# A change to a kernel

A Trainium2 kernel in raw Bass. Each change is traced through the code before it is run; then its result is given, and at the end why.

## The inputs

From the reference program:

~~~python
D_MODEL = 1024
BATCH = 1
SEQ = 512
DEPTH = 1
HEAD_DIM = 64
ROPE_THETA = 10000.0
RMS_EPS = 1e-6
NEG_INF = -1e30
Q_BLOCK = 64
A_HEADS = 8
IDX_HEADS = 8
IDX_DIM = 32
DSA_TOPK_MAX = 256
B_HEADS = 8
B_KV_HEADS = 2
B_GROUP = B_HEADS // B_KV_HEADS
CMP_LEN = 32
CMP_STRIDE = 16
CMP_HIDDEN = 128
SLC_LEN = 64
SLC_TOPN = 16
WINDOW = 512
N_GROUPS = 4
EXPERTS_PER_GROUP = 8
N_EXPERTS = N_GROUPS * EXPERTS_PER_GROUP
TOP_K_INNER = 2
D_EXPERT = 256
MOE_BLOCK = 256
IN_SPLITS = (A_HEADS * HEAD_DIM, HEAD_DIM, HEAD_DIM, IDX_HEADS * IDX_DIM, IDX_DIM, IDX_HEADS,
             B_HEADS * HEAD_DIM, 6 * B_KV_HEADS * HEAD_DIM, 3 * B_HEADS, D_MODEL, D_MODEL)
IN_WIDTH = sum(IN_SPLITS)
SPLIT_POINTS = tuple(int(v) for v in np.cumsum(IN_SPLITS)[:-1])
DEPTH_2 = 2
MIX_WIDTH = D_MODEL
ATT_WIDTH = MIX_WIDTH // 2
FOURIER_WIDTH = MIX_WIDTH - ATT_WIDTH
N_HEADS = 8
HEAD_DIM_2 = ATT_WIDTH // (2 * N_HEADS)
V_HEAD_DIM = 2 * HEAD_DIM_2
N_FGROUPS = 4
Q_BLOCK_2 = 128
def setup_inputs(seed=0):
    out = dict(first_inputs(seed))
    for name, value in second_inputs(seed + 1).items():
        if name != "x":
            out[name + "_2"] = value
    return out
def setup_inputs(seed=0):
    import zlib
    import numpy as np
    out = dict(_drawn_inputs(seed))
    spreads = {}
    factors = {'pe_k': 8.0,
     'b_group': 8.0,
     'b_expert': 8.0,
     'norm_final': 2.699,
     'ln_in_g_2': 5.126,
     'ln_in_b_2': 3.022,
     'subln_g_2': 38.45,
     'b_f_2': 34.529,
     'ln1_g_2': 3.953,
     'ln1_b_2': 3.587,
     'ln2_g_2': 3.871,
     'ln2_b_2': 10.131}
    for name, (base, spread) in spreads.items():
        noise = np.random.default_rng([zlib.crc32(name.encode()), seed]).standard_normal(out[name].shape)
        drawn = base * np.exp(spread * noise) if base else spread * noise
        out[name] = jnp.asarray(drawn.astype(out[name].dtype))
    for name, factor in factors.items():
        out[name] = (out[name] * factor).astype(out[name].dtype)
    return out
~~~

## The kernel

This version passes the check below. Parts that the changes do not touch are left out, as marked.

~~~python
from contextlib import ExitStack
import math
import numpy as np
import concourse.bass as bass
from concourse import mybir
F32 = mybir.dt.float32
F32R = mybir.dt.float32r
I32 = mybir.dt.int32
U32 = mybir.dt.uint32
ALU = mybir.AluOpType
ACT = mybir.ActivationFunctionType
AX = mybir.AxisListType.X
P = 128
S = 512
D = 1024
NT = S // P
# ... lines 17 to 22 left out
NOROW = 2048
ALPHA = (2.0 * 2) ** 0.25
SC32 = 32.0 ** -0.5
# ... lines 26 to 31 stand in the diff
    def __init__(self, nc):
        self.nc, self.n = nc, 0
        self.base = (nc.sbuf_base + 63) // 64 * 64
        self.size = (nc.sbuf_usable_end - self.base) // 32 * 8
        self.pos = 0
    def place(self, dt, *dims):
        n = int(np.prod(dims))
        if dt == F32R and n >= 128:
            self.line()
# ... lines 41 to 43 left out
        assert self.pos <= self.size, (self.pos, self.size)
# ... lines 45 to 50 left out
    def line(self):
        while (self.base + 4 * self.pos - LINE_AT) % LINE:
            self.pos += 8
    def f(self, *dims):
        return self.place(F32, *dims)
    def r(self, *dims):
        return self.place(F32R, *dims)
class Chain:
    def __init__(self, e, sem, n=0):
        self.e, self.sem, self.n = e, sem, n
# ... lines 61 to 70 left out
def weight_chunks(io):
    chunks, at, twins = [], {}, {}
    def add(name, w, kt, ks, cols, cw, rows="(k p) n -> p k n"):
# ... lines 74 to 91 left out
    for l in range(2):
# ... lines 93 to 106 left out
        for src in DN_FROM:
            for c in range(6):
                n = min(2, 11 - 2 * c)
                if isinstance(src, int):
                    chunks.append((io["sums"][l][src][:, 2 * c:2 * c + n, :], n, 512))
                else:
                    k, f = 11 * src[0] + 2 * c, 512 * src[1]
                    chunks.append((wd[:, k:k + n, f:f + 512], n, 512))
    return chunks, at, twins
# ... lines 116 to 118 left out
def raw_places(n, first, end):
    loads, place, held, landed = [], [], {}, {}
    i = 0
    while i < n:
        cells = PAIRS[(i - first) // 2 % len(PAIRS)] if first <= i < end else SINGLES[i % RAW]
        loads.append((i, cells, max((held[c] for c in cells if c in held), default=None)))
        landed[cells[0]] = landed.get(cells[0], 0) + 1
        for c in cells:
            held[c] = i
# ... lines 128 to 142 stand in the diff
    return place, before
def build_program(nc, io):
    with ExitStack() as ctx:
        sems = {}
        goes_on = {
# ... lines 148 to 150 left out
            "wr": ("w1k", 16), "sg": ("w1k", 48), "br": ("w1v", 16), "c1": ("w1v", 48), "x": ("invf", 16), "gD": ("invf", 32), "tr_hp": ("const", 8),
            "lp": ("w2", 48), "out": ("x0", 32),
            "m_s": ("at_s", 96), "m_m": ("at_m", 96), "m_x": ("at_x", 96), "m_r": ("at_r", 48), "m_t": ("at_t", 96), "m_h": ("at_h", 48),
            "m_l": ("at_l", 48), "m_pv": ("at_pv", 48), "tr_v": ("at_p", 96), "tr_h1": ("aq_dup", 5), "jb_mm": ("aq_tr", 13),
# ... lines 155 to 174 left out
        def sem(name):
            name = goes_on.get(name, (name,))[0]
            if name not in sems:
                sems[name] = ctx.enter_context(nc.semaphore("s_" + name))
            return sems[name]
        def at(name, n=0):
            return sem(name), goes_on.get(name, (name, 0))[1] + n
        M = Memory(nc)
        ti = M.place(I32, 96)
        bank = [ctx.enter_context(nc.psum_tensor(f"b{i}", [P, 512], F32)) for i in range(8)]
        H2 = nc.dram_tensor("s_h2", [S, D], F32).ap()
        GT = nc.dram_tensor("s_gt", [16, P, S], F32).ap()
        Y2 = nc.dram_tensor("s_y2", [2 * S, D], F32).ap()
        WS = [[nc.dram_tensor(f"s_ws{l}{n}", [P, 11, 512], F32).ap() for n in range(4)] for l in range(2)]
# ... lines 189 to 195 stand in the diff
            goes_on[m] = (a, ATT[a] + 16 * landed[cell])
        for name, cell in (("ws_in0", 4), ("ws_in1", 6), ("ws_in2", 8), ("ws_in3", 10), ("ws_add", 12), ("ws_out", 14)):
            goes_on[name] = (f"w_raw{cell}", 16 * landed[cell])
        def halved_by(i):
            assert i not in WHOLE
            return i + 1 if i < CH["up0"] else i + 1 - len(WHOLE)
# ... lines 202 to 209 left out
        whi = [M.r(1024) for _ in range(HL)]
        wlo = [M.r(1024) for _ in range(HL)]
# ... lines 212 to 234 left out
        M.pos = HT1
# ... lines 236 to 257 left out
        M.pos = KQ
        KS = [M.f(512) for _ in range(3)]
        QS = [M.f(512) for _ in range(2)]
        M.pos = HT1
        QS.append(M.f(512))
        sm = M.f(3, 8)
        M.pos = TM1
# ... lines 265 to 269 left out
        M.pos = OAB
        OA = (M.r(4, 512), M.r(4, 512))
        OB = (M.r(4, 512), M.r(4, 512))
        M.pos = FX
# ... lines 274 to 279 left out
        M.pos = X1E
# ... lines 281 to 284 left out
        M.pos = X1E
        XTO = [(M.r(8, 128), M.r(8, 128)) for _ in range(2)]
        ATO = (M.r(2, 128), M.r(2, 128))
        M.pos = XN0
# ... lines 289 to 293 left out
        M.pos = HT0
# ... lines 295 to 300 left out
        M.pos = HT0 + 3072
# ... lines 302 to 327 left out
        M.pos = OW0
# ... lines 329 to 331 left out
        M.pos = ring0
# ... lines 333 to 335 left out
        M.pos = M.size - 3072
        gF, gL, bL = M.f(1024), M.f(1024), M.f(1024)
        M.pos = X1E
# ... lines 339 to 348 left out
        NHhi, NHlo = M.r(8, 512), M.r(8, 512)
        LAY = M.pos
# ... lines 351 to 353 left out
        M.pos = LAY
# ... lines 355 to 366 left out
        M.line()
# ... lines 368 to 371 left out
        AB = (NHlo[:, 0:4, :], NHlo[:, 4:8, :])
        M.pos = PT0
        c1, wf = M.f(256), M.f(512)
        M.pos = EE0 + 2048
        C1s, wfR = (M.r(256), M.r(256)), (M.r(512), M.r(512))
        M.pos = EE0
# ... lines 378 to 383 stand in the diff
        XS = M.pos
        SL = [M.f(512) for _ in range(2)]
        WA4 = []
        for pos, end in ((DA0, EE0), (EE0 + 2048, XS), (EE0 + 3072, XS), (XS + 1024, UU0)):
            M.pos = pos
            WA4.append(M.f(2, 512))
            assert M.pos <= end
        M.pos = EE0
        WA1 = [M.f(1, 512) for _ in range(4)]
        M.pos = UU0
        gD, bD = M.f(1024), M.f(1024)
        M.pos = UU0
        SA = M.f(11, 256)
        assert M.pos <= M.size
# ... lines 398 to 403 stand in the diff
            met[e] = met.get(e, 0) + 4
            e.drain().then_inc(sem("meet"), 1)
            e.wait_ge(sem("meet"), met[e])
        def view(x, i):
            _, a, b = chunks[i]
            return x[:, 0:a * b].rearrange("p (a b) -> p a b", a=a)
        def flat(x, i):
            return x[:, 0:chunks[i][1] * chunks[i][2]]
        def load_chunks(e, first, end):
            for i, cells, before in LOADS:
                if not first <= i < end:
                    continue
                if before in WHOLE:
                    e.wait_ge(*at("w_used", before + 1))
                elif before is not None:
                    e.wait_ge(*at("w_lo", halved_by(before)))
                elif RING <= cells[0] < GAINS:
                    e.wait_ge(*at("w_used", CH["up0"]))
                elif GATED <= cells[0] < RING:
                    e.wait_ge(*at("mg_v", 40))
                elif cells[0] >= TAIL:
                    e.wait_ge(*at("w_used", CH["wout"]))
                if len(cells) == 1:
                    e.dma_start(view(raw[cells[0]], i), chunks[i][0]).then_inc(sem(f"w_raw{cells[0]}"), 16)
                else:
                    _, a, b = chunks[i]
                    d = raw2[cells[0] // 2].rearrange("p a b -> p (a b)").rearrange("p (a b) -> p a b", a=2 * a)
                    e.dma_start(d, twins[i]).then_inc(sem(f"w_raw{cells[0]}"), 16)
# ... lines 432 to 435 left out
        def load_quads(e, l, g):
            wd = io["w_down_2"][l].rearrange("(k p) n -> p k n", p=P)
            n = min(2, 11 - 2 * g)
            if g == 0:
                e.wait_ge(*at("w_used", CH[f"gu{l}"] + 1))
                e.wait_ge(*at("ff_s", 22 * l + 1))
            elif g == 5:
                e.wait_ge(*at("ln_ov", 8 * l + 8))
# ... lines 444 to 448 left out
        def store_sums(e, l, g):
            n = min(2, 11 - 2 * g)
            for turn, x in enumerate((0, 1, 2, 3)):
                e.wait_ge(*at("ws_add", sums_before(l, g, turn + 1)))
                e.dma_start(WS[l][(0, 2, 1, 3)[x]][:, 2 * g:2 * g + n, :], sum_rows(g)[x]).then_inc(sem("ws_out"), 16)
        def add_quads(e, l, g, turns):
            for turn in turns:
                out, other = ((0, 1), (1, 2), (2, 0), (3, 2))[turn]
                for x in (out, other):
                    e.wait_ge(*at(f"ws_in{x}", 16 * (6 * l + (6 if g >= 4 else g + 1))))
                if turn:
                    e.wait_ge(*at("ws_add", sums_before(l, g, turn)))
                a, b = sum_rows(g)[out], sum_rows(g)[other]
                e.tensor_tensor(a, a, b, ALU.add).then_inc(sem("ws_add"), 1)
        def load_layer(e, l, first):
            gu, dn = CH[f"gu{l}"], CH[f"dn{l}"]
            for g in range(5):
                i = gu + 4 * g + 8
                load_chunks(e, first, i)
# ... lines 468 to 482 stand in the diff
                halved["hi"] += 1
                if i in WHOLE:
                    continue
                cell, of, n_landed = RX[i]
# ... lines 487 to 492 stand in the diff
                i = halved["lo"]
                halved["lo"] += 1
                if i in WHOLE:
                    continue
                e.wait_ge(*at("w_hi", halved_by(i)))
                e.tensor_tensor(flat(wlo[HX[i]], i), flat(raw[RX[i][0]], i), fr(flat(whi[HX[i]], i)), ALU.subtract).then_inc(sem("w_lo"), 1)
        def chunk(e, i):
            e.wait_ge(*at("w_lo", halved_by(i)))
            return view(whi[HX[i]], i), view(wlo[HX[i]], i)
# ... lines 502 to 505 left out
        def mm3(e, out, xh, xl, yh, yl, start, stop):
            e.matmul(out, xh, yh, start=start, stop=False, skip_group_check=True)
            e.matmul(out, xh, yl, start=False, stop=False, skip_group_check=True)
            return e.matmul(out, xl, yh, start=False, stop=stop, skip_group_check=True)
        def gemm_tail(e, name, units, xhi, xlo, banks, behind):
            w = []
            for t in range(NT):
                sl = slice(t * P, t * P + P)
                for n, (i, ks) in enumerate(units):
                    if t == 0:
                        w.append(chunk(e, i))
                    hi, lo = w[n]
# ... lines 518 to 520 left out
                    if t == 3:
                        m.then_inc(sem("w_used"), 1)
                if t < 3:
                    m.then_inc(sem("mm_" + name), 1)
                behind(t)
        def gemm_tok(e, name, c0, xhi, xlo, kt, width, banks, free, after=None, tail=0, behind=None, head=0):
            for j in range(len(banks)):
                last = tail if j == len(banks) - 1 else 0
                for s in range(0 if j else head, kt // 2 - last):
                    i = c0 + j * (kt // 2) + s
                    hi, lo = chunk(e, i)
                    for kk in range(2):
                        k = 2 * s + kk
                        for t in range(NT):
                            if k == 0:
                                free(e, j, t)
                            sl = slice(t * P, t * P + P)
                            m = mm3(e, bank[banks[j][t]][:, 0:width], xhi[:, k, sl], xlo[:, k, sl], hi[:, kk, :], lo[:, kk, :], k == 0, k == kt - 1)
                            if k == kt - 1 and t < 3:
                                m.then_inc(sem("mm_" + name), 1)
                    m.then_inc(sem("w_used"), 1)
# ... lines 542 to 546 left out
        def tok_done(e, name, c0, kt, j, t):
            if t < 3:
                e.wait_ge(*at("mm_" + name, 3 * j + t + 1))
            else:
                e.wait_ge(*at("w_used", c0 + (j + 1) * (kt // 2)))
        def gemm_feat(e, name, c0, xhi, xlo, kt, bs, free, after=None):
            for s in range(kt // 4):
                hi, lo = chunk(e, c0 + s)
                for kk in range(4):
                    k = 4 * s + kk
                    for f in range(2):
                        if k == 0:
                            free(e, f)
                        sl = slice(f * P, f * P + P)
                        m = mm3(e, bank[bs[f]][:, :], hi[:, kk, sl], lo[:, kk, sl], xhi[:, k, :], xlo[:, k, :], k == 0, k == kt - 1)
                        if k == kt - 1 and f == 0:
                            m.then_inc(sem("mm_" + name), 1)
# ... lines 564 to 569 stand in the diff
                c = slice(256 * half, 256 * half + 256)
                e.wait_ge(*at("tr_lo", 8 * u + 4 * half + 4))
                for f, k in [(f, k) for q in range(2) for f in range(2) for k in range(4 * q, 4 * q + 4)] if half == 0 else [(f, k) for k in range(8) for f in range(2)]:
                    if half == 0 and f == 0 and k % 4 == 0:
                        w.append(chunk(e, c0 + k // 4))
                    hi, lo = w[k // 4]
                    sl = slice(f * P, f * P + P)
                    m = mm3(e, bank[bs[f]][:, c], hi[:, k % 4, sl], lo[:, k % 4, sl], xhi[:, k, c], xlo[:, k, c], k == 0, k == 7)
                    if half == 1 and k == 7 and f == 0:
                        m.then_inc(sem("mm_" + name), 1)
                    if half == 0 and f == 1 and k == 3:
                        amid(0)
                    elif half == 0 and f == 0 and k % 4 == 3:
                        amid(1 + k // 4)
            m.then_inc(sem("w_used"), 2)
        def turn_pe(e, u, t, src, banks):
            for g in range(2):
                b = banks[2 * (t % 2) + g]
                if t > 1:
                    e.wait_ge(*(at("tr_lo", 8 * u + 2 * (t - 2) + g + 1) if u < 2 else at("tr_v", 6 * (u - 2) + 2 * (t - 2) + g + 1)))
# ... lines 590 to 597 left out
        def turn_dve(e, u, t, hi, lo, banks):
            for g in range(2):
# ... lines 600 to 602 left out
                e.tensor_tensor(l, pv, fr(h), ALU.subtract).then_inc(sem("tr_lo"), 1)
        def ev_free(e, n, t, g):
            e.wait_ge(*at("tr_pe", 8 * (n + 2) + 2 * t + g + 1))
            e.wait_ge(*at("tr_lo", 8 * (n + 2) + (2 * t - 1 + g if t else 0)))
        def gained_act(e, n, t, hi, banks):
            for g in range(2 if t < 2 else 1):
                ev_free(e, n, t, g)
                for k in range(4):
                    m = e.activation(EV[g][:, k * P:k * P + P], bank[banks[2 * (t % 2) + g]][:, k * P:k * P + P], ACT.Identity,
                                     bias=LNT[:, n, 1, 4 * g + k:4 * g + k + 1], scale=LNT[:, n, 0, 4 * g + k:4 * g + k + 1])
                m.then_inc(sem("tr_v"), 1)
            if t == 3:
                e.wait_ge(*at("tr_v", 6 * n + 6))
                e.activation(hi[:, 0:4, t * P:t * P + P], EV[0].rearrange("p (k n) -> p k n", k=4), ACT.Copy).then_inc(sem("tr_hi"), 1)
        def gained_pool(e, n, t, hi):
            e.wait_ge(*at("tr_v", 6 * n + (2 * t + 1 if t < 2 else 5)))
            e.tensor_copy(hi[:, 0:4, t * P:t * P + P], EV[0].rearrange("p (k n) -> p k n", k=4)).then_inc(sem("tr_hp"), 1)
        def gained_dve(e, n, t, banks):
# ... lines 621 to 624 left out
            m.then_inc(sem("tr_h1"), 1)
        def gained_hi(e, n, t, hi):
            e.wait_ge(*(at("tr_v", 6 * n + 2 * t + 2) if t < 2 else at("tr_h1", 6 * n + 2 * t - 1)))
            e.tensor_copy(hi[:, 4:8, t * P:t * P + P], EV[1].rearrange("p (k n) -> p k n", k=4)).then_inc(sem("tr_h1"), 1)
        def gained_lo(e, n, t, hi, lo):
            for g in ((0, 1) if t < 3 else (1, 0)):
                h, l = hi[:, 4 * g:4 * g + 4, t * P:t * P + P], lo[:, 4 * g:4 * g + 4, t * P:t * P + P]
                if g == 1:
                    e.wait_ge(*at("tr_h1", 6 * n + (t + 1 if t < 2 else 2 * t)))
                elif t < 3:
                    e.wait_ge(*at("tr_hp", 3 * n + t + 1))
                else:
                    e.wait_ge(*at("tr_hi", 16 + n + 1))
                e.tensor_tensor(l, EV[g].rearrange("p (k n) -> p k n", k=4), fr(h), ALU.subtract).then_inc(sem("tr_lo"), 1)
        def settle(e, n, t, g, b):
            e.wait_ge(*at("tr_pe", 8 * (n + 2) + 2 * t + 2))
            ln_gain(e, n, t, g)
            e.wait_ge(*at("ln_ga", 4 * n + t + 1))
            e.tensor_tensor(Hs[:, t, :], Hs[:, t, :], b, ALU.add).then_inc(sem("ln_ov"), 1)
# ... lines 644 to 655 left out
        ln_mv = lnb[:, 48:56].rearrange("p (t w) -> p t w", t=4)
        ln_r, ln_n = lnb[:, 56:60], lnb[:, 60:64]
        def ln_half(e, t, s):
            e.bn_stats(ln_bn[:, t, s, :], Hs[:, t, 512 * s:512 * s + 512]).then_inc(sem("ln_c"), 1)
        def ln_stats(e, u, t):
# ... lines 661 to 664 left out
            e.wait_ge(*at("ln_c", n))
            e.bn_aggr(ln_mv[:, t, :], ln_bn[:, t, :, :].rearrange("p s w -> p (s w)")).then_inc(sem("ln_c"), 1)
            e.wait_ge(*at("ln_c", n + 1))
            e.tensor_scalar(ln_n[:, t:t + 1], ln_mv[:, t, 1:2], 1e-5, None, ALU.add).then_inc(sem("ln_st"), 1)
        def ln_root(e, u, t):
            e.wait_ge(*at("ln_st", 4 * u + t + 1))
            e.tensor_tensor(ln_r[:, t:t + 1], ln_n[:, t:t + 1], eps[:, 0:1], ALU.pow).then_inc(sem("ln_rs"), 1)
        def ln_shift(e, u, t):
            e.wait_ge(*at("ln_rs", 4 * u + t + 1))
            e.tensor_scalar(ln_n[:, t:t + 1], ln_mv[:, t, 0:1], ln_r[:, t:t + 1], -1.0, ALU.mult, ALU.mult).then_inc(sem("ln_nm"), 1)
        def ln_apply(e, u, t):
            e.wait_ge(*at("ln_nm", 4 * u + t + 1))
            e.activation(Hs[:, t, :], Hs[:, t, :], ACT.Identity, bias=ln_n[:, t:t + 1], scale=ln_r[:, t:t + 1]).then_inc(sem("ln_ap"), 1)
        def ln_gain(e, u, t, g):
            e.wait_ge(*at("ln_ap", 4 * u + t + 1))
            e.tensor_tensor(Hs[:, t, :], Hs[:, t, :], g, ALU.mult).then_inc(sem("ln_ga"), 1)
        def ln_offset_pool(e, u, t, b):
            e.wait_ge(*at("ln_ga", 4 * u + t + 1))
            e.tensor_tensor(Hs[:, t, 0:384], Hs[:, t, 0:384], b[:, 0:384], ALU.add).then_inc(sem("ln_og"), 1)
        def ln_offset_dve(e, u, t, b):
            e.wait_ge(*at("ln_ga", 4 * u + t + 1))
            e.tensor_tensor(Hs[:, t, 384:1024], Hs[:, t, 384:1024], b[:, 384:1024], ALU.add).then_inc(sem("ln_ov"), 1)
# ... lines 687 to 780 left out
        def tensor_norm1(e):
            e.wait_ge(*at("const", 8))
            w = []
            def first_products(t):
                e.wait_ge(*at("tr_lo", 2 * t + 2))
                sl = slice(t * P, t * P + P)
                for s in range(HEAD):
                    if t == 0:
                        w.append(chunk(e, CH["proj"] + s))
                    hi, lo = w[s]
# ... lines 791 to 794 left out
                        m.then_inc(sem("w_used"), 1)
# ... lines 796 to 1286 left out
        def att_pv(e, k):
            b, qt, w, x = att_tile(k)
            _, kv, pr, first, last, cmp_, _ = branches[b]
# ... lines 1290 to 1514 left out
            e.tensor_copy(H2T[t % 2][:, 4:8, :], bank[2 * (t % 2) + 1][:, :].rearrange("p (k n) -> p k n", k=4)).then_inc(sem("tr_lo"), 2)
# ... lines 1516 to 1826 left out
        def tensor_experts(e):
# ... lines 1828 to 1849 left out
                m.then_inc(sem("w_used"), 1)
            def turn(c):
                i = c % 2
                e.wait_ge(*at("mo_ac", c + 1))
                if c >= 1:
                    e.wait_ge(*at("mo_ah", c))
                else:
                    e.wait_ge(*at("rv", 31))
                for f in range(2):
                    m = e.transpose(bank[6][:, f * CAP:f * CAP + CAP], SG[i][0:CAP, f * P:f * P + P], ident[0:CAP, 0:CAP])
                m.then_inc(sem("mo_at"), 1)
            def down(c):
# ... lines 1862 to 1872 left out
                    m.then_inc(sem("w_used"), 1)
# ... lines 1874 to 1981 left out
        def tensor_over(e, j):
            hi, lo = XTO[j % 2]
# ... lines 1984 to 2067 left out
        def tensor_final(e):
            def turn(t):
                e.wait_ge(*at("ln_ap", t + 1))
                turn_pe(e, 2, t, X1[:, t, :], B03)
# ... lines 2072 to 2096 left out
                e.bn_stats(ln_bn[:, t, h, :], YA[2 * t + 1][:, 512 * h:512 * h + 512]).then_inc(sem("ln_c"), 1)
            e.wait_ge(*at("ln_c", 3 * t + 2))
            e.bn_aggr(ln_mv[:, t, :], ln_bn[:, t, :, :].rearrange("p s w -> p (s w)")).then_inc(sem("ln_c"), 1)
# ... lines 2100 to 2131 left out
        def no_wait(e, *_):
# ... lines 2133 to 2147 left out
        def swapped(l, banks):
            return tuple(b ^ (4 * l) for b in banks)
# ... lines 2150 to 2187 left out
        def block_job(e, l, j, halfway):
            kind, n = j[0], int(j[1])
            first = n % 2 == 0
            c0 = CH[f"mix{l}"] + BLK[f"{kind}{n - n % 2}"]
            o = lb(l)[jbank[j]]
            for tt in range(2 if kind == "V" else 1):
                for s in range(2):
                    if (tt if kind == "V" else s) == 1 and (kind != "V" or s == 0):
                        halfway()
                    hi, lo = chunk(e, c0 + s)
                    for kk in range(4):
                        k = 4 * s + kk
                        if kind == "V":
                            sl = slice((2 * (n % 2) + tt) * P, (2 * (n % 2) + tt) * P + P)
                            m = mm3(e, o[:, 256 * tt:256 * tt + 256], NHhi[:, k, sl], NHlo[:, k, sl], hi[:, kk, :], lo[:, kk, :], k == 0, k == 7)
                        else:
                            sl = slice((n % 2) * P, (n % 2) * P + P)
                            m = mm3(e, o[:, :], hi[:, kk, sl], lo[:, kk, sl], NHhi[:, k, :], NHlo[:, k, :], k == 0, k == 7)
                    if not first and s == 0 and (kind != "V" or tt == 1):
                        m.then_inc(sem("w_used"), 1)
            return m
        def tensor_job(e, l, j, s=0, halfway=no_wait):
# ... lines 2210 to 2219 left out
            elif kind == "C":
                e.wait_ge(*at("uf_l", 4 * l + n + 1))
                for i in range(4):
                    sl = slice(i * P, i * P + P)
                    w = [x[:, i // 2, n * P:n * P + P] for x in WC]
                    m = mm3(e, o[:, sl], UF[0][:, n, sl], UF[1][:, n, sl], w[0], w[1], True, True)
            elif kind == "D":
                job_left(e, l, f"C{n}")
                for i in range(4):
                    if i % 2 == 0:
                        hi, lo = chunk(e, CH[f"dft{l}"] + i // 2)
                    sl = slice(i * P, i * P + P)
# ... lines 2232 to 2240 left out
            if j in by_used:
                m.then_inc(sem("w_used"), 2 if kind == "D" else 1)
# ... lines 2243 to 2327 left out
        def tensor_values(e, l, m_):
            p, half = m_ // 2, m_ % 2
            o = lb(l)[6][:, 256 * half:256 * half + 256]
            e.wait_ge(*at("m_h", NST * l + 2 * m_ + 2))
            e.wait_ge(*at("m_l", NST * l + 2 * m_ + 2))
            if half == 0 and p > 0:
# ... lines 2334 to 2339 left out
            for kt in range(NT):
                for hh in range(2):
                    m = e.matmul(o[64 * hh:64 * hh + 64, :], VV[:, kt, 2 * p + hh, :], PT2[2 * hh + m_ % 2][:, kt, :], start=kt == 0, stop=kt == 3, skip_group_check=True)
# ... lines 2343 to 2349 stand in the diff
                mm3(e, lb(l)[4 + cs][:, :], C1s[0][:, cs * P:cs * P + P], C1s[1][:, cs * P:cs * P + P], wfR[0], wfR[1], True, True).then_inc(sem("w_mm"), 1)
            for s in range(NST + 2):
                if s < NST:
# ... lines 2353 to 2364 left out
        def q0_done(e, l, x):
            if x == 0:
                e.wait_ge(*at(f"mm_fh{l}", 1))
            elif x == 1:
                e.wait_ge(*at("w_used", CH[f"mix{l}"] + 2))
            elif x == 2:
                e.wait_ge(*at(f"mm_k{l}", 1))
            else:
                e.wait_ge(*at("w_used", CH[f"mix{l}"] + 4))
# ... lines 2374 to 2440 left out
        def vector_normed(e, l, p):
            e.wait_ge(*at("n_h", 4 * l + p + 1))
            e.tensor_tensor(CTlo[:, p, :], OO[p % 2], fr(CThi[:, p, :]), ALU.subtract).then_inc(sem("n_l"), 1)
# ... lines 2444 to 2447 left out
        def vector_mixer(e, l):
# ... lines 2449 to 2462 left out
            for x in range(2):
                e.wait_ge(*at("qk0_h", 4 * l + x + 1))
                e.scalar_tensor_tensor(out=QT[1][:, x, :], in0=lb(l)[4 + x][:, :], scalar=qsc[:, x:x + 1], in1=fr(QT[0][:, x, :]),
                                       op0=ALU.mult, op1=ALU.subtract).then_inc(sem("qk0_l"), 1)
            lo_to(e, c0 + 6)
            e.wait_ge(*(at("gL", 32) if l == 0 else at("gD", 32)))
            e.wait_ge(*at("spl_h", 2 * l + 1))
            e.tensor_tensor(C1s[1], c1, fr(C1s[0]), ALU.subtract).then_inc(sem("spl"), 2)
            e.wait_ge(*at("spl_h", 2 * l + 2))
            e.tensor_tensor(wfR[1], wf, fr(wfR[0]), ALU.subtract).then_inc(sem("spl"), 2)
# ... lines 2473 to 2476 left out
            for x in range(2, 4):
                e.wait_ge(*at("qk0_h", 4 * l + x + 1))
                e.tensor_tensor(KT[1][:, x - 2, :], lb(l)[4 + x][:, :], fr(KT[0][:, x - 2, :]), ALU.subtract).then_inc(sem("qk0_l"), 1)
# ... lines 2480 to 2528 left out
        def gpsimd_mixer(e, l):
            c0 = CH[f"mix{l}"]
            for s in range(NST):
                if 1 <= s <= 12:
# ... lines 2533 to 2536 left out
                    e.tensor_tensor(flat(wlo[HX[i]], i), flat(raw[RX[i][0]], i), fr(flat(whi[HX[i]], i)), ALU.subtract).then_inc(sem("w_lo"), 1)
                if 9 <= s < 13:
# ... lines 2539 to 2542 left out
                    e.tensor_tensor(UC[1][:, g, :], u[:, 0:2], fr(UC[0][:, g, :]), ALU.subtract).then_inc(sem("uc_l"), 1)
# ... lines 2544 to 2559 left out
        WO_K = (4, 6, 0, 2)
        def tensor_wo(e, l):
            c0 = CH[f"wo{l}"]
            def wo_chunk(n):
                j, k0 = n // 4, WO_K[n % 4]
                hi, lo = chunk(e, c0 + n)
                for kk in range(2):
# ... lines 2567 to 2571 left out
                    for t in range(NT):
                        sl = slice(t * P, t * P + P)
# ... lines 2574 to 2576 left out
                m.then_inc(sem("w_used"), 1)
# ... lines 2578 to 2606 left out
        def residual(e, name, c0, kt, j, t, banks):
            d = Hs[:, t, 512 * j:512 * j + 512]
            if j == 0:
                e.wait_ge(*at("ln_ov", 4 * int(name[2]) * 2 + 4 * (name[:2] == "dn") + t + 1))
# ... lines 2611 to 2630 left out
        def tensor_ffn(e, l):
            for i in range(11):
# ... lines 2633 to 2636 left out
                def free_up(e, f, i=i):
                    if i >= 2:
                        e.wait_ge(*at("ff_u", 22 * l + 2 * (i - 2) + f + 1))
# ... lines 2640 to 2645 left out
        DOWN_TURN = (2, 3, 4, 5)
        DOWN_PARTS = ((0, 4), (4, 8), (8, 11))
        def tensor_down(e, l):
            c0 = CH[f"dn{l}"]
            def one(q, k, kk, x, hi, lo):
                ah, al = DA[q % 2]
                sl = slice(x * P, x * P + P)
                return mm3(e, bank[swapped(l, DOWN_BANKS[q])[x]][:, :], ah[:, k, sl], al[:, k, sl], hi[:, kk, :], lo[:, kk, :],
                           k == 0 and q not in (3, 5), k == 10 and q not in (1, 3))
            def turn(t):
                e.wait_ge(*at("ln_ap", 8 + t + 1))
                turn_pe(e, 4, t, Hs[:, t, :], DOWN_TURN)
            for q in range(7):
                if q == 0:
                    e.wait_ge(*at("ff_u", 22 * l + 20))
                elif q in (2, 4):
                    e.wait_ge(*at("ff_u", 22 * l + 22))
                elif q in (3, 5, 6):
                    e.wait_ge(*at(f"res_dn{l}", {3: 4, 5: 10, 6: 2}[q]))
# ... lines 2665 to 2698 stand in the diff
                hi_to(e, c0 + 1 + HL)
                for f in range(2):
                    n = 22 * l + 2 * i + f
                    if f == 1:
                        e.wait_ge(*at("w_used", c0 + 2))
# ... lines 2704 to 2707 left out
                    if i >= 1:
                        e.wait_ge(*at("ff_u", n - 1))
                    e.activation(SL[f], bank[o + f][:, :], ACT.Silu).then_inc(sem("ff_s"), 1)
                hi_to(e, min(c0 + 3 + HL, len(chunks)))
                for f in range(2):
                    k = 2 * i + f
                    e.wait_ge(*at("ff_u", 22 * l + k + 1))
# ... lines 2715 to 2718 left out
            meet(e)
        def down_block(q):
            return (None, None, SA, FR[:, 0:11, 0:256], FR[:, 11:22, 0:256], FR[:, 0:11, 256:512], FR[:, 11:22, 256:512])[q]
        def scalar_down(e, l):
# ... lines 2723 to 2729 stand in the diff
                    e.wait_ge(*at("w_used", c0 + 6 * q))
                    e.activation(DA[(q + 1) % 2][0][:, k0:k1, :], down_block(q + 1)[:, k0:k1, :], ACT.Copy).then_inc(sem("da_hi"), 1)
                if (q, c) == (2, 2):
# ... lines 2733 to 2759 stand in the diff
                    e.wait_ge(*at("ff_s", n + 1))
                    e.tensor_tensor(FR[:, 2 * i + f, :], bank[o + 2 + f][:, :], SL[f], ALU.mult).then_inc(sem("ff_u"), 1)
                    if f == 0 and i < 5:
                        add_quads(e, l, i, (0, 1))
                if i < 4:
                    if i == 0:
                        e.wait_ge(*at("gO", 32 * (l + 1)))
# ... lines 2767 to 2774 stand in the diff
            d, b = Hs[:, t, 512 * j:512 * j + 512], bank[swapped(l, DOWN_BANKS[q])[t % 2]][:, :]
            if before == 0:
                e.wait_ge(*at("ln_ov", 8 * l + 4 + t + 1))
# ... lines 2778 to 2784 left out
        def down_stats(e, l, t, s, n, m):
            u = 2 + 2 * l
            down_half(e, l, t, s, n)
            e.wait_ge(*at("ln_c", 12 * u + m))
            e.bn_aggr(ln_mv[:, t, :], ln_bn[:, t, :, :].rearrange("p s w -> p (s w)")).then_inc(sem("ln_c"), 1)
            e.wait_ge(*at("ln_c", 12 * u + m + 1))
            e.tensor_scalar(ln_n[:, t:t + 1], ln_mv[:, t, 1:2], 1e-5, None, ALU.add).then_inc(sem("ln_st"), 1)
        def down_sums(e, l, q):
            e.wait_ge(*at("w_used", CH[f"dn{l}"] + 6 * q + 6))
# ... lines 2794 to 2812 left out
            elif q == 5:
                for t in (2, 3):
                    down_sum(e, l, q, t, 1, 11 + t, 5 + t, ALU.subtract)
# ... lines 2816 to 2819 left out
        def down_last(e, l, t):
            if t == 2:
                e.wait_ge(*at(f"mm_dn{l}", 1))
            else:
                e.wait_ge(*at("w_used", CH[f"dn{l}"] + 42))
            down_sum(e, l, 6, t, 0, 15 + t, 13 + t, ALU.add)
            down_stats(e, l, t, 0, 15 + t, 5 + 2 * t)
        def vector_down(e, l):
# ... lines 2828 to 2834 stand in the diff
                    e.wait_ge(*at("da_hi", 15 * l + 3 * (q - 1) + c - 2))
# ... lines 2836 to 2873 stand in the diff
                if k >= 11:
                    c = Chain(e, *at("da_s", 44 * l + 4 * j))
                    a11, a21, a12, a22 = FR[:, j, 0:256], FR[:, j, 256:512], FR[:, k, 0:256], FR[:, k, 256:512]
                    e.wait_ge(*at("ff_u", 22 * l + k + 1))
                    c.inc(e.tensor_tensor(SA[:, j, :], a21, a22, ALU.subtract))
                    c.wait()
                    c.inc(e.tensor_tensor(a21, a11, a21, ALU.subtract))
                    c.wait()
                    c.inc(e.tensor_tensor(a11, SA[:, j, :], a11, ALU.subtract))
                e.wait_ge(*at("ff_h", 22 * l + k + 1))
                if k == 11:
                    e.wait_ge(*at("ln_ov", 8 * l + 8))
                ah, al = DA[k < 11]
                e.tensor_tensor(al[:, j, :], FR[:, k, 0:256], fr(ah[:, j, :]), ALU.subtract).then_inc(sem("ff_l"), 1)
# ... lines 2888 to 2892 left out
            meet(e)
        def gpsimd_down(e, l):
# ... lines 2895 to 2919 stand in the diff
            tensor_attention(e)
            tensor_merge(e)
# ... lines 2922 to 3025 left out
~~~

## The check

Each version is built for the chip and then run in the instruction-level simulator with its race detector on. The run must end, and the outputs must be finite and agree with the reference within bounds. A version can fail by a data race, a semaphore race, a deadlock, NaN or inf, wrong values, a read of memory that it has not written, or a refusal by the build. The simulator fills memory that was never written with NaN and refuses most reads of bytes that still belong to an earlier tile.

## Change 1, to the kernel above

~~~diff
--- before.py
+++ after.py
@@ -26,6 +26,7 @@
 LAM = [0.8 - 0.6 * math.exp(-0.3 * l) for l in range(2)]
 RAW = 4
 HL = 3
+AHEAD = 4
 QA, KA, VA, QI, KI, WI, QB, KVB, GB = 0, 512, 576, 640, 896, 928, 936, 1448, 2216
 LINE, LINE_AT = 512, 64
 class Memory:
@@ -128,15 +129,21 @@
             place.append((c, cells[0], 16 * landed[cells[0]]))
             i += 1
     return loads, place, landed
-def halves_places(n, apart, whole):
+def down_slot(p, r):
+    a = [(r + x) % HL for x in range(3)]
+    if p >= 36:
+        return (HL, *a, HL + 5, HL + 6)[p - 36]
+    return HL + 1 + p - 32 if p >= 32 else (*a, HL, HL + 1, HL + 2, HL + 3, HL + 4)[p % 8]
+def halves_places(n, apart, whole, downs):
     place, before, last, r = [], [], {}, 0
     for i in range(n):
         if i in whole:
             place.append(None)
             before.append(None)
             continue
-        s = HL if i in apart else r % HL
-        r += i not in apart
+        down = [i - d for d in downs if d <= i < d + 42]
+        s = HL if i in apart else down_slot(down[0], r) if down else r % HL
+        r += i not in apart and not down
         place.append(s)
         before.append(last.get(s))
         last[s] = i
@@ -189,7 +196,7 @@
         chunks, CH, twins = weight_chunks({**io, "sums": WS})
         WHOLE = range(CH["up0"], CH["mix0"])
         LOADS, RX, landed = raw_places(len(chunks), CH["up0"], CH["mix0"])
-        HX, HB = halves_places(len(chunks), (CH["gu0"], CH["mix1"], CH["gu1"]), WHOLE)
+        HX, HB = halves_places(len(chunks), (CH["gu0"], CH["mix1"], CH["gu1"]), WHOLE, (CH["dn0"], CH["dn1"]))
         ATT = {"at_s": 96, "at_m": 96, "at_x": 96, "at_r": 48, "at_t": 96, "at_h": 48, "at_l": 48, "at_p": 96}
         for cell, a, m in ((20, "at_s", "m_s"), (22, "at_m", "m_m"), (24, "at_x", "m_x"), (26, "at_r", "m_r"), (18, "at_t", "m_t"), (16, "at_h", "m_h"), (28, "at_l", "m_l"), (30, "at_p", "tr_v")):
             goes_on[f"w_raw{cell}"] = (a, ATT[a])
@@ -378,6 +385,8 @@
         gO, bO = M.f(1024), M.f(1024)
         M.pos = LAY
         FR = M.f(22, 512)
+        M.line()
+        DA1 = M.pos
         DA = [None, (M.r(11, 256), M.r(11, 256))]
         DA0 = M.pos
         DA[0] = (M.r(11, 256), M.r(11, 256))
@@ -398,6 +407,16 @@
         M.pos = XS
         whi.append(M.r(1024))
         wlo.append(M.r(1024))
+        M.pos = LAY - 8192
+        for x in range(4):
+            whi.append(M.r(1024))
+            wlo.append(M.r(1024))
+        assert M.pos == LAY
+        M.pos = DA1
+        for x in range(2):
+            whi.append(M.r(1024))
+            wlo.append(M.r(1024))
+        assert M.pos <= DA0
         EV = DUP
         Hs = X1
         def meet(e):
@@ -468,15 +487,22 @@
                 load_quads(e, l, g)
                 if g == 4:
                     load_quads(e, l, 5)
-                load_chunks(e, i, i + 2)
+                first = i + 4 if g == 4 else i + 2
+                load_chunks(e, i, first)
                 store_sums(e, l, g)
                 if g == 4:
                     store_sums(e, l, 5)
-                first = i + 2
             load_chunks(e, first, dn + 12)
             e.wait_ge(*at("ws_out", 16 * 24 * (l + 1)))
             load_chunks(e, dn + 12, dn + 42)
         halved = {"hi": 0, "lo": 0}
+        def down_place_free(e, l, s):
+            if s == HL:
+                e.wait_ge(*at("ff_u", 22 * l + 22))
+            elif s > HL + 4:
+                e.wait_ge(*at("w_used", CH[f"dn{l}"] + 36))
+            elif s > HL:
+                e.wait_ge(*at("w_used", CH[f"dn{l}"]))
         def hi_to(e, n):
             while halved["hi"] < n:
                 i = halved["hi"]
@@ -487,6 +513,9 @@
                 e.wait_ge(*at(f"w_raw{of}", n_landed))
                 if HB[i] is not None:
                     e.wait_ge(*at("w_used", HB[i] + 1))
+                for l in range(2):
+                    if CH[f"dn{l}"] <= i < CH[f"dn{l}"] + 42:
+                        down_place_free(e, l, HX[i])
                 e.activation(flat(whi[HX[i]], i), flat(raw[cell], i), ACT.Copy).then_inc(sem("w_hi"), 1)
         def lo_to(e, n):
             while halved["lo"] < n:
@@ -564,6 +593,20 @@
                 m.then_inc(sem("w_used"), 1)
                 if after:
                     after(e, s)
+        def feat_half(e, name, c0, xhi, xlo, bs, u, half, w):
+            c = slice(256 * half, 256 * half + 256)
+            e.wait_ge(*at("tr_lo", 8 * u + 4 * half + 4))
+            for k in range(8):
+                if half == 0 and k % 4 == 0:
+                    w.append(chunk(e, c0 + k // 4))
+                hi, lo = w[k // 4]
+                for f in range(2):
+                    sl = slice(f * P, f * P + P)
+                    m = mm3(e, bank[bs[f]][:, c], hi[:, k % 4, sl], lo[:, k % 4, sl], xhi[:, k, c], xlo[:, k, c], k == 0, k == 7)
+                    if half == 1 and k == 7 and f == 0:
+                        m.then_inc(sem("mm_" + name), 1)
+            if half == 1:
+                m.then_inc(sem("w_used"), 2)
         def feat_halves(e, name, c0, xhi, xlo, bs, u, amid):
             w = []
             for half in range(2):
@@ -2343,7 +2386,8 @@
             m.then_inc(sem("m_pv"), 1)
         def tensor_mixer(e, l):
             c0 = CH[f"mix{l}"]
-            gemm_feat(e, f"k{l}", c0 + 2, NHhi, NHlo, 8, swapped(l, (6, 7)), no_wait)
+            if l == 0:
+                gemm_feat(e, "k0", c0 + 2, NHhi, NHlo, 8, (6, 7), no_wait)
             e.wait_ge(*at("spl", 4 * l + 4))
             for cs in range(2):
                 e.wait_ge(*at("qk0_l", 4 * l + cs + 1))
@@ -2665,34 +2709,45 @@
                 for c in range(6):
                     if q == 0:
                         e.wait_ge(*at("ff_l", 22 * l + min(13 + 2 * c, 22)))
-                    elif q >= 2 and c % 2 == 0:
+                    elif 2 <= q < 6 and c % 2 == 0:
                         e.wait_ge(*at("da_lo", 15 * l + 3 * (q - 2) + c // 2 + 1))
-                    if q == 6 and c >= 3:
+                    if q == 6:
                         continue
                     hi, lo = chunk(e, c0 + 6 * q + c)
                     for kk in range(chunks[c0 + 6 * q + c][1]):
                         for x in range(2):
                             m = one(q, 2 * c + kk, kk, x, hi, lo)
                     m.then_inc(sem("w_used"), 1)
-                    if l == 0 and (q, c) == (5, 5):
-                        e.wait_ge(*at("res_dn0", 8))
-                        turn(0)
-                    if l == 0 and (q, c) == (6, 2):
-                        e.wait_ge(*at("res_dn0", 16))
-                        turn(1)
-            w = [chunk(e, c0 + 36 + c) for c in (3, 4, 5)]
+            if l == 0:
+                e.wait_ge(*at("res_dn0", 8))
+                turn(0)
+            w = []
             for x in range(2):
-                for c in (3, 4, 5):
-                    hi, lo = w[c - 3]
+                for c in range(6):
+                    if x == 0:
+                        if c % 2 == 0:
+                            e.wait_ge(*at("da_lo", 15 * l + 12 + c // 2 + 1))
+                        w.append(chunk(e, c0 + 36 + c))
+                    hi, lo = w[c]
                     for kk in range(chunks[c0 + 36 + c][1]):
                         m = one(6, 2 * c + kk, kk, x, hi, lo)
                     if x == 1:
                         m.then_inc(sem("w_used"), 1)
-                if x == 0:
-                    m.then_inc(sem(f"mm_dn{l}"), 1)
+                    elif c == 5:
+                        m.then_inc(sem(f"mm_dn{l}"), 1)
+                    elif l == 0 and c == 4:
+                        e.wait_ge(*at("res_dn0", 16))
+                        turn(1)
             if l == 0:
                 e.wait_ge(*at("res_dn0", 12))
-                feat_halves(e, "fh1", CH["mix1"], NHhi, NHlo, (0, 1), 4, lambda f: turn({1: 2, 2: 3}[f]) if f else None)
+                turn(2)
+                w = ([], [])
+                feat_half(e, "fh1", CH["mix1"], NHhi, NHlo, (0, 1), 4, 0, w[0])
+                turn(3)
+                e.wait_ge(*at("res_dn0", 18))
+                feat_half(e, "k1", CH["mix1"] + 2, NHhi, NHlo, (6, 7), 4, 0, w[1])
+                feat_half(e, "fh1", CH["mix1"], NHhi, NHlo, (0, 1), 4, 1, w[0])
+                feat_half(e, "k1", CH["mix1"] + 2, NHhi, NHlo, (6, 7), 4, 1, w[1])
         def scalar_ffn(e, l):
             for i in range(11):
                 o, c0 = 4 * ((i + l) % 2), CH[f"gu{l}"] + 4 * i
@@ -2723,7 +2778,7 @@
             c0 = CH[f"dn{l}"]
             for p in range(42):
                 q, c = divmod(p, 6)
-                hi_to(e, c0 + p + 1)
+                hi_to(e, min(c0 + p + 1 + AHEAD, c0 + 42))
                 if 1 <= q <= 5 and c >= 3:
                     k0, k1 = DOWN_PARTS[c - 3]
                     e.wait_ge(*at("da_s", 44 * l + 44))
@@ -2733,27 +2788,25 @@
                     e.wait_ge(*at("da_lo", 15 * l + 3))
                     e.dma_start(gD, io["ln2_g_2"][l:l + 1, :].rearrange("a n -> (a n)").partition_broadcast(P)).then_inc(sem("gD"), 16)
                     e.dma_start(bD, io["ln2_b_2"][l:l + 1, :].rearrange("a n -> (a n)").partition_broadcast(P)).then_inc(sem("gD"), 16)
-                elif (q, c) == (5, 5):
-                    ln_apply(e, 2 + 2 * l, 0)
-                elif (q, c) == (6, 0):
-                    ln_apply(e, 2 + 2 * l, 1)
-                elif l == 0 and (q, c) == (6, 3):
-                    gained_act(e, 2, 0, NHhi, DOWN_TURN)
-                elif l == 0 and (q, c) == (6, 5):
-                    hi_to(e, CH["mix1"] + 1)
-                    gained_act(e, 2, 1, NHhi, DOWN_TURN)
-            ln_apply(e, 2 + 2 * l, 2)
             if l == 0:
+                ln_apply(e, 2, 0)
+                ln_apply(e, 2, 1)
+                gained_act(e, 2, 0, NHhi, DOWN_TURN)
+                gained_act(e, 2, 1, NHhi, DOWN_TURN)
                 hi_to(e, CH["mix1"] + 2)
+                ln_apply(e, 2, 2)
+                hi_to(e, CH["mix1"] + 3)
                 gained_act(e, 2, 2, NHhi, DOWN_TURN)
-            ln_apply(e, 2 + 2 * l, 3)
-            if l == 0:
+                hi_to(e, CH["mix1"] + 4)
+                ln_apply(e, 2, 3)
                 gained_act(e, 2, 3, NHhi, DOWN_TURN)
-                hi_to(e, CH["mix1"] + 4)
+            meet(e)
         def vector_ffn(e, l):
             for i in range(11):
                 o, c0 = 4 * ((i + l) % 2), CH[f"gu{l}"] + 4 * i
                 lo_to(e, c0 + 3 + HL)
+                if i == 5:
+                    add_quads(e, l, 5, (0, 1, 2, 3))
                 for f in range(2):
                     n = 22 * l + 2 * i + f
                     e.wait_ge(*(at(f"mm_up{l}", i + 1) if f == 0 else at("w_used", c0 + 4)))
@@ -2767,8 +2820,6 @@
                     settle(e, 1 + 2 * l, i, gO, bO)
                 if i < 5:
                     add_quads(e, l, i, (2, 3))
-                if i == 4:
-                    add_quads(e, l, 5, (0, 1, 2, 3))
             vector_down(e, l)
             meet(e)
         def down_sum(e, l, q, t, j, n, before, op):
@@ -2828,7 +2879,7 @@
             c0, u = CH[f"dn{l}"], 2 + 2 * l
             for p in range(42):
                 q, c = divmod(p, 6)
-                lo_to(e, c0 + p + 1)
+                lo_to(e, min(c0 + p + 1 + AHEAD, c0 + 42))
                 if 1 <= q <= 5 and c >= 3:
                     k0, k1 = DOWN_PARTS[c - 3]
                     ah, al = DA[(q + 1) % 2]
@@ -2836,38 +2887,41 @@
                     e.tensor_tensor(al[:, k0:k1, :], down_block(q + 1)[:, k0:k1, :], fr(ah[:, k0:k1, :]), ALU.subtract).then_inc(sem("da_lo"), 1)
                 if c == 2 and q >= 1:
                     down_sums(e, l, q - 1)
-                if (q, c) == (5, 4):
-                    ln_shift(e, u, 0)
-                    ln_shift(e, u, 1)
-                elif (q, c) == (6, 4):
-                    if l == 0:
-                        gained_hi(e, 2, 0, NHhi)
-                        gained_lo(e, 2, 0, NHhi, NHlo)
-                    else:
-                        e.wait_ge(*at("gD", 64))
-                        for t in (0, 1):
-                            ln_gain(e, 4, t, gD)
-                            ln_offset_dve(e, 4, t, bD)
+                if l == 0 and (q, c) == (5, 4):
+                    ln_shift(e, 2, 0)
+                    ln_shift(e, 2, 1)
             if l == 0:
-                lo_to(e, CH["mix1"] + 1)
+                gained_hi(e, 2, 0, NHhi)
+                gained_lo(e, 2, 0, NHhi, NHlo)
+                down_last(e, 0, 2)
+                ln_shift(e, 2, 2)
                 gained_hi(e, 2, 1, NHhi)
                 gained_lo(e, 2, 1, NHhi, NHlo)
-            down_last(e, l, 2)
-            ln_shift(e, u, 2)
-            if l == 0:
                 lo_to(e, CH["mix1"] + 2)
-            down_last(e, l, 3)
-            ln_shift(e, u, 3)
-            for t in (2, 3):
-                if l == 0:
+                down_last(e, 0, 3)
+                lo_to(e, CH["mix1"] + 3)
+                ln_shift(e, 2, 3)
+                for t in (2, 3):
                     gained_dve(e, 2, t, DOWN_TURN)
                     gained_hi(e, 2, t, NHhi)
                     gained_lo(e, 2, t, NHhi, NHlo)
-                else:
-                    ln_gain(e, 4, t, gD)
-                    ln_offset_dve(e, 4, t, bD)
-            if l == 0:
-                lo_to(e, CH["mix1"] + 4)
+                    lo_to(e, CH["mix1"] + 4)
+            else:
+                e.wait_ge(*at("gD", 64))
+                for t in range(NT):
+                    if t >= 2:
+                        down_last(e, 1, t)
+                    centred(e, t)
+                    closed(e, t)
+        def centred(e, t):
+            e.wait_ge(*at("ln_c", 48 + (4, 6, 10, 12)[t]))
+            e.scalar_tensor_tensor(out=Hs[:, t, :], in0=Hs[:, t, :], scalar=ln_mv[:, t, 0:1], in1=gD, op0=ALU.subtract, op1=ALU.mult).then_inc(sem("ln_ga"), 1)
+        def closed(e, t):
+            e.wait_ge(*at("ln_rs", 16 + t + 1))
+            e.wait_ge(*at("ln_ga", 16 + t + 1))
+            for h in range(2):
+                x = Hs[:, t, 512 * h:512 * h + 512]
+                e.scalar_tensor_tensor(out=x, in0=x, scalar=ln_r[:, t:t + 1], in1=bD[:, 512 * h:512 * h + 512], op0=ALU.mult, op1=ALU.add).then_inc(sem("ln_ov"), 1)
         def gpsimd_ffn(e, l):
             for k in range(22):
                 j = k % 11
@@ -2895,25 +2949,21 @@
             u = 2 + 2 * l
             ln_root(e, u, 0)
             ln_root(e, u, 1)
-            for t in (0, 1):
-                if l == 0:
-                    gained_pool(e, 2, t, NHhi)
-                else:
-                    ln_offset_pool(e, 4, t, bD)
+            if l == 0:
+                gained_pool(e, 2, 0, NHhi)
             ln_root(e, u, 2)
+            if l == 0:
+                gained_pool(e, 2, 1, NHhi)
             ln_root(e, u, 3)
             if l == 0:
                 gained_pool(e, 2, 2, NHhi)
-            else:
-                for t in (2, 3):
-                    ln_offset_pool(e, 4, t, bD)
         def sync_out(e):
             ov = io["out"].rearrange("(t p) n -> p t n", p=P)
             for t in range(NT):
-                e.wait_ge(*at("ln_og", t + 1))
-                e.wait_ge(*at("ln_ov", 16 + t + 1))
-                e.dma_start(ov[:, t, :], Hs[:, t, :]).then_inc(sem("out"), 16)
-            e.wait_ge(*at("out", 16 * NT))
+                for h in range(2):
+                    e.wait_ge(*at("ln_ov", 16 + 2 * t + h + 1))
+                    e.dma_start(ov[:, t, 512 * h:512 * h + 512], Hs[:, t, 512 * h:512 * h + 512]).then_inc(sem("out"), 16)
+            e.wait_ge(*at("out", 32 * NT))
         def tensor_program(e):
             tensor_norm1(e)
             tensor_proj(e)
~~~

### Trace

1. The diff in order:
- `AHEAD = 4`.
- `down_slot`/`halves_places`: places for the 42 down chunks of each layer, indices 0 to 9.
- `DA1` is recorded. Four pairs are appended at `LAY - 8192` and two at `DA1`.
- `load_layer`: at g 4, `first` is `i + 4`.
- `down_place_free` is called in `hi_to`.
- `feat_half` is new. `tensor_mixer` runs the k product only for l 0.
- `tensor_down`: q 6 is split by x, the turns move, and k1 runs here.
- `scalar_down`: look-ahead, LN work after the loop, and a `meet(e)` at the end.
- `vector_ffn`: `add_quads(5)` moves to i 5.
- `vector_down`: new tail, `centred`, `closed`.
- `gpsimd_down`: pool offset removed. `sync_out`: half-row stores.

2. Are the new pairs in bounds? `NHhi, NHlo = M.r(8, 512), M.r(8, 512)` takes 8192 words up to LAY, and four pairs of 2048 words fill exactly that, so `assert M.pos == LAY` holds. 4096 bytes is a multiple of LINE, so `line()` adds nothing. At DA1, two pairs are 4096 words, while `DA[1]` holds 2 x 2816 = 5632, so `assert M.pos <= DA0` holds. `whi` then has indices 0..2, 3 (XS), 4..7, 8..9, which matches `HL + 6` = 9.

3. Are those bytes free when written? p = 4 gives s = 4, and `down_place_free` waits `w_used` for `CH[dn]`, so the gate/up products have read NHhi/NHlo. p = 3 gives place 3 and waits `ff_u` 22l+22. p = 40 gives place 8 and waits `w_used` dn+36, when q 5 (DA[1]) has finished; q 6 reads DA[0]. p = 32..35 repeat 4..7, with HB at 28..31. p = 36..39 take 3, a0, a1, a2, whose last users are 27, 24, 25, 26. All are released before q 6, so `hi_to` up to dn+42 needs no q 6 use.

4. Can the look-ahead starve the raw ring? At p = 0 the scalar converts up to dn+4. Loading dn+4 needs the `w_lo` of dn+0, done in `vector_ffn` by `lo_to(c0 + 3 + HL)` at i 10, which reaches dn+2. Later the vector engine runs the same four ahead. At p = 36 both wait for `w_used` dn+36. The DA blocks for q 6 were made at p = 33..35 and `down_sums(4)` at p = 32, both earlier in those streams. There is no cycle in the printed lines.

5. NHhi is written again at l 0 by `gained_pool` and `gained_hi`, behind `tr_v`, which follows `tr_pe` of turn(0). That turn stands after all q 5 products in the tensor stream, and MATMULs complete in program order by the Trainium skill's TensorE page. Places 4..7 are no longer read by then.

6. q 6: x = 0 walks c = 0..5, with turn(1) after c 4 behind `res_dn0` 16. The vector reaches `down_sums(5)` at p = 38 needing only `w_used` dn+36. `mm_dn` rises at x 0, c 5, before `down_last(2)` needs it. `w_used` rises six times at x 1. mix1+0 takes place 3 after p 36, and mix1+1..+3 take a0..a2 after p 37..39, all released at x 1.

7. Tail at l 0: turn(2) needs `ln_ap` 11, from `ln_shift` 2 after `down_last(2)`. The first fh1 half needs `tr_lo` for t 0 and 1 and mix1+0, +1. turn(3) needs `ln_ap` 12, behind `hi_to(mix1+4)`, whose place was released at p 39. `res_dn0` 18 is waited before k1 writes banks 6 and 7. `w_used` rises 2 for fh1 and then 2 for k1, in chunk order. DOWN_BANKS is left out, so the bank overlap of turns 0 and 1 with q 6 is not decided here.

8. Tail at l 1: `down_last(2)` has m = 5+4 = 9, so its aggregate makes `ln_c` 48+10. For t 3, m = 11 gives 48+12. Both match `(4, 6, 10, 12)`. `closed` waits `ln_rs` and `ln_ga` 16+t+1, and `ln_ga` previously also rose from 16 here. `(x-mean)*g`, then `*r+b`, is the same normalization. `ln_ov` rises twice per t, matching `16 + 2 * t + h + 1`. `out` receives 8 x 16 = 128 = 32*NT. gD and bD are waited at 64.

9. The added `meet(e)`. Its body is `met[e] = met.get(e, 0) + 4`, `e.drain().then_inc(sem("meet"), 1)`, `e.wait_ge(sem("meet"), met[e])`. Each call adds one, and each engine's threshold rises by 4, so four engines must call it equally often. Which calls existed? The kernel shows one closing `scalar_ffn` (before `def down_block`), one after `vector_down(e, l)` in `vector_ffn`, and one closing `gpsimd_ffn`. The tensor engine's is in left-out lines.

10. Does the diff take away the `scalar_ffn` call? The hunk at 2665 ends at 2698 with offset +55, and the next starts at 2723 -> 2778, again +55. Nothing between changed, and that `meet(e)` stands there. The old `scalar_down` ended with `hi_to(e, CH["mix1"] + 4)` and no meet. So the scalar engine gains one meeting per layer, and no other engine gains one.

11. Count for layer 0, with k equal earlier meetings per engine. The first scalar meeting is satisfied by one call from each of the others, at 4(k+1). The scalar's next call adds one, making 4(k+1)+1, and waits for 4(k+2). The other three must reach their following `meet`, in layer 1. Vector needs `w_hi` on the way there, tensor needs chunks through `w_lo`, which follows `w_hi`, and these come only from the scalar stream, now stopped. Even without that dependence, the totals over both layers are 4K+2 increments against a last scalar threshold of 4(K+2) = 4K+8.

12. Could `scalar_down` be uncalled? It is the printed code that converts the down chunks and fills DA for q ≥ 2, so the down product depends on it. Its call site is left out, but whichever side of the old `meet` it lies on, the count is the same.

13. Weighing: the places, the LN tail and the stores close on printed lines. The unmatched meeting stops the scalar engine on every schedule, before any output is stored. The forecast is a hang on semaphore `meet`.

Verdict before the run: it deadlocks (chance of passing: 7 in 100).

### Result

The version deadlocked.

~~~text
DeadlockException: Deadlock detected!
simulate(): machine quiescent with 12 timeline(s) still parked — deadlock:
  Core 0: ACT waits for PL, PL waits for ACT.
  The program has branches, so an instruction said to be still to come may never run.
  Core 0: ACT is stuck at I-17726 (DMACopy, kernel.py:2420): s_meet (Sem185) is 9 and must be >= 12. PL I-3034 (Drain, just before kernel.py:2941) would add 1, but comes 59 instructions after I-2918, where PL is stuck; 8 more instructions would add to it.
  Core 0: PL is stuck at I-2918 (EventSemaphore, just before kernel.py:2581): s_w_hi (Sem180) is 168 and must be >= 171. ACT I-17737 (Activation, kernel.py:519) would add 1, but comes 8 instructions after I-17726, where ACT is stuck; 107 more instructions would add to it.
  Core 0: SP is stuck at I-916 (DMACopy, kernel.py:446): s_w_lo (Sem107) is 168 and must be >= 169. PL I-2919 (TensorTen
~~~

## Trying a fix

Steps 9 to 11 found it: `s_meet` 9 is two meetings plus ACT's unmatched `meet(e)` from `scalar_down`, short of 12; drop it. Step 7 missed another fault: layer 1's `k1` moved from `swapped(1, (6, 7))`, banks 2 and 3, to 6 and 7, while `lb(l)[4 + x]` readers stayed.

~~~diff
--- before.py
+++ after.py
@@ -2745,8 +2745,9 @@
                 feat_half(e, "fh1", CH["mix1"], NHhi, NHlo, (0, 1), 4, 0, w[0])
                 turn(3)
-                e.wait_ge(*at("res_dn0", 18))
-                feat_half(e, "k1", CH["mix1"] + 2, NHhi, NHlo, (6, 7), 4, 0, w[1])
+                e.wait_ge(*at("tr_v", 17))
+                e.wait_ge(*at("tr_h1", 15))
+                feat_half(e, "k1", CH["mix1"] + 2, NHhi, NHlo, (2, 3), 4, 0, w[1])
                 feat_half(e, "fh1", CH["mix1"], NHhi, NHlo, (0, 1), 4, 1, w[0])
-                feat_half(e, "k1", CH["mix1"] + 2, NHhi, NHlo, (6, 7), 4, 1, w[1])
+                feat_half(e, "k1", CH["mix1"] + 2, NHhi, NHlo, (2, 3), 4, 1, w[1])
         def scalar_ffn(e, l):
             for i in range(11):
@@ -2801,5 +2802,4 @@
                 ln_apply(e, 2, 3)
                 gained_act(e, 2, 3, NHhi, DOWN_TURN)
-            meet(e)
         def vector_ffn(e, l):
             for i in range(11):
~~~

Each engine again meets once per feed-forward, so ACT goes on to the `w_hi` that PL wants. The `k1` product returns to the banks its unchanged readers use; `tr_v` 17 and `tr_h1` 15 mark the end of both reads of turn(2) there, and neither depends on `k1`. The remaining risk is a fault in left-out lines, such as the delayed `add_quads` for g 5 against reuse of its rows, or a miscounted tail in layer 1. Chance of passing: 66 in 100.

The patched version passed the check.

The run confirms that the deadlock is gone and that the whole program passes; it was not run on a chip. Both hunks ran together, so neither is proven alone. That `tr_h1` 15 ends a bank read rests on the left-out body of `gained_dve`. The unmatched meeting is cured, not hidden. The patch gives up overlap of `k1`'s first half with the reads of turn(2); the other moves of the change stay.

## Why change 1 failed

The threshold rule decides the case: in the printed body of `meet`, a call raises its engine's own threshold by four but the count by one, so the engines that meet must call it equally often. Before the change, `scalar_down` ended without a meeting.

A second rule covers the banks: a product must land where its readers look. The old call took both banks from the layer through `swapped`. A chip would be harmed by the meeting too: the counts and the engine streams come from the program, so the same waits would never be met (not run).

The trace in hindsight. The forecast was right, and steps 9 to 11 decided it.

Step 13 is false in "the places, the LN tail and the stores close": step 7 noted the banks of `k1` but did not follow the readers. The deadlock came first, so no run shows what keys left there would have done. `lb` is left out, but the version before the change passed with the same readers and the swapped banks. The patched version uses those banks again.

In step 4, `lo_to(c0 + 3 + HL)` at i 10 stops before dn+2, so the last chunk it converts is dn+1; dn+0, which the step needs, is included.

The call site of `scalar_down` is left out, so the printed lines do not decide whether the ninth increment of `s_meet` is its `meet(e)` or the one that closes `scalar_ffn`. By step 12 the count is the same either way. Step 7 left the `DOWN_BANKS` overlap open; the patched version's pass shows no failure from that overlap.

To carry over. When a change adds, moves or removes a counted barrier such as `meet`, count its calls per engine, including one already closing the caller. When a product moves out of a per-layer function, recompute its swapped banks against the readers.
